# A change to a kernel

A Trainium2 kernel in Tile. Each change is traced through the code before it is run; then its result is given, and at the end why.

## The inputs

From the reference program:

~~~python
D_MODEL = 1024
BATCH = 1
SEQ = 1024
DEPTH = 2
DEC_BATCH = 1
DEC_SEQ = 32
PAST_LEN = 128
CHUNK = 64
N_A = DEPTH // 2
N_B = DEPTH - N_A
D_MIX = D_MODEL
CONV_W = 3
N_HEADS = 16
HEAD_DIM = D_MODEL // N_HEADS
D_ATT = N_HEADS * HEAD_DIM
D_FF = 2816
Q_BLOCK = 128
EPS = 1e-6
kernel_name = "yoco_shortconv_fox_convffn_step"
_drawn_inputs = setup_inputs
def setup_inputs(seed: int = 0) -> dict:
    key = jax.random.key(seed)
    ks = jax.random.split(key, 24)
    f32 = jnp.float32
    nrm = lambda k, shape, s: jax.random.normal(k, shape, f32) * s
    gain = lambda k, shape: 1.0 + 0.01 * jax.random.normal(k, shape, f32)
    w_kv = nrm(ks[9], (D_MODEL, 2 * D_ATT + N_HEADS), D_MODEL ** -0.5)
    w_kv = w_kv.at[:, 2 * D_ATT:].multiply(0.1)
    return {
        "x_prompt": nrm(ks[0], (BATCH, SEQ, D_MODEL), 1.0),
        "x_sample": nrm(ks[1], (DEC_BATCH, DEC_SEQ, D_MODEL), 1.0),
        "state_conv_a": nrm(ks[2], (N_A, DEC_BATCH, CONV_W - 1, D_MIX), 1.0),
        "state_ffn_conv": nrm(ks[3], (DEPTH, DEC_BATCH, CONV_W - 1, 2 * D_FF), 1.0),
        "cache_k": nrm(ks[4], (DEC_BATCH, PAST_LEN, N_HEADS, HEAD_DIM), 1.0),
        "cache_v": nrm(ks[5], (DEC_BATCH, PAST_LEN, N_HEADS, HEAD_DIM), 1.0),
        "cache_logf": jax.nn.log_sigmoid(4.0 + 0.1 * jax.random.normal(ks[6], (DEC_BATCH, PAST_LEN, N_HEADS), f32)),
        "a_norm": gain(ks[7], (N_A, D_MODEL)),
        "w_a_in": nrm(ks[8], (N_A, D_MODEL, 3 * D_MIX), D_MODEL ** -0.5),
        "a_conv_w": nrm(ks[10], (N_A, CONV_W, D_MIX), CONV_W ** -0.5),
        "w_a_out": nrm(ks[11], (N_A, D_MIX, D_MODEL), D_MIX ** -0.5),
        "kv_norm": gain(ks[12], (D_MODEL,)),
        "w_kv": w_kv,
        "b_f": 4.0 + 0.1 * jax.random.normal(ks[13], (N_HEADS,), f32),
        "b_norm": gain(ks[14], (N_B, D_MODEL)),
        "w_q": nrm(ks[15], (N_B, D_MODEL, D_ATT), D_MODEL ** -0.5),
        "w_o": nrm(ks[16], (N_B, D_ATT, D_MODEL), D_ATT ** -0.5),
        "ffn_norm": gain(ks[17], (DEPTH, D_MODEL)),
        "w_ffn_up": nrm(ks[18], (DEPTH, D_MODEL, 2 * D_FF), D_MODEL ** -0.5),
        "ffn_conv_w": nrm(ks[19], (DEPTH, CONV_W, 2 * D_FF), CONV_W ** -0.5),
        "w_ffn_down": nrm(ks[20], (DEPTH, D_FF, D_MODEL), D_FF ** -0.5),
        "final_norm": gain(ks[21], (D_MODEL,)),
    }
def setup_inputs(seed=0):
    import zlib
    import numpy as np
    out = dict(_drawn_inputs(seed))
    spreads = {}
    factors = {'cache_logf': 200.0,
     'a_norm': 3.829,
     'kv_norm': 157.76,
     'b_norm': 200.0,
     'ffn_norm': 26.765,
     'final_norm': 163.425,
     'cache_k': 29.063,
     'cache_v': 37.474}
    for name, (base, spread) in spreads.items():
        noise = np.random.default_rng([zlib.crc32(name.encode()), seed]).standard_normal(out[name].shape)
        drawn = base * np.exp(spread * noise) if base else spread * noise
        out[name] = __import__('jax').numpy.asarray(drawn.astype(out[name].dtype))
    for name, factor in factors.items():
        out[name] = (out[name] * factor).astype(out[name].dtype)
    return out
~~~

## The kernel

This version passes the check below. Parts that the changes do not touch are left out, as marked.

~~~python
from contextlib import ExitStack, contextmanager
from itertools import zip_longest
import numpy as np
import concourse.bass as bass
import concourse.bacc as bacc
import concourse.tile as tile
from concourse import mybir
from concourse.bass_utils import run_bass_kernel_spmd
from concourse.masks import make_identity
F32 = mybir.dt.float32
BF = mybir.dt.bfloat16
F32R = mybir.dt.float32r
AF = mybir.ActivationFunctionType
OP = mybir.AluOpType
D = 1024
SEQ = 1024
DEC = 32
PAST = 128
HEADS = 16
HD = 64
DFF = 2816
EPS = 1e-6
TT = SEQ + DEC
S0 = SEQ
PAD = 2
TC = TT + PAD
CA = ((0, 384), (384, 768), (768, TT))
LO, HI = slice(0, 64), slice(64, 128)
HALF = ((LO, HI), (HI, LO))
CH = ((0, 352), (352, 704), (704, TT))
HALVES = ((0, TT // 2), (TT // 2, TT))
HB = TT // 2
QB = HB // 2
SIDE = TT // 12
WID = TT + 2 * PAD
ENDS = tuple((i, i + TT // 4) for i in range(0, TT, TT // 4))
NK = D // 128
NF = DFF // 128
NP = HEADS // 2
SLOTS = 20
UPSLOTS = 14
NEG = -3.0e38
ORDER = (0, 2, 1, 3)
BANKS = dict(d=(3, 512), s=(2, 1024), o=(1, 512))
UPBANKS = dict(d=(2, 512), p=(3, 1024))
WIDE = ''.join(t * n for t, (n, _) in BANKS.items())
AHEAD = 30
MATMULS = 6
def spread(c, before, less=0):
    cut = [(max(c[0], a), min(c[1], b), i) for i, (a, b) in enumerate(((0, SEQ), (SEQ, TT)), 1)]
    if not before:
        return [(slice(*c), slice(*c))]
    return [(slice(a, b), slice(a + i * before - less, b + i * before - less)) for a, b, i in cut if a < b]
class InOrder:
    def __init__(self, tc, engine):
        self.tc, self.engine = tc, engine
    def __getattr__(self, name):
        f = getattr(self.engine, name)
        return lambda *a, **k: self.tc.keep_in_program_order(f(*a, **k))
class Strict:
    def __init__(self, tc, nc):
        self.nc = nc
        self.tensor, self.vector, self.scalar = (InOrder(tc, e) for e in (nc.tensor, nc.vector, nc.scalar))
    def __getattr__(self, name):
        return getattr(self.nc, name)
class Net:
    def __init__(self, ctx, tc, a):
        self.tc, self.nc, self.a = tc, tc.nc, a
        self.xp = ctx.enter_context(tc.tile_pool(name="xp", bufs=3 * NK))
        self.wp = ctx.enter_context(tc.tile_pool(name="wp", bufs=4))
        self.cp = ctx.enter_context(tc.tile_pool(name="cp", bufs=1))
        self.sm = ctx.enter_context(tc.tile_pool(name="sm", bufs=2))
        self.dr = ctx.enter_context(tc.tile_pool(name="dr", bufs=1, space=bass.MemoryType.DRAM))
        self.wide = True
        self.turn = 0
        self.xd = [[self.dr.tile([128, HB], F32, name=f"xd{m}{i}") for i in range(2)] for m in range(NK)]
        self.last = []
# ... lines 78 to 80 left out
    def strict(self):
        nc, self.nc = self.nc, Strict(self.tc, self.nc)
        yield
        self.nc = nc
    def at(self, steps, fn):
        self.due.setdefault(self.step + steps, []).append(fn)
    def job(self, fn, cost=0.5, wait=0, label=None):
        self.jobs.append((self.step + wait, cost, fn, label))
    def until(self, label):
        while label and any(j[3] == label for j in self.jobs):
            self.jobs.pop(0)[2]()
    def tick(self, room=1.0):
        self.step += 1
        for fn in self.due.pop(self.step, ()):
            fn()
        while self.jobs and room > 0 and self.jobs[0][0] <= self.step:
            _, cost, fn, _ = self.jobs.pop(0)
            fn()
            room -= cost
    def finish(self):
        while self.due:
            self.tick(0)
        for _, _, fn, _ in self.jobs:
            fn()
        self.jobs = []
    def keep(self, name, shape=None, dt=F32):
        return self.xp.tile(shape or [128, TT], dt, name=name, tag="x")
    def slot(self, name, shape=None, dt=F32, tag="slot", bufs=None):
        return self.ph.tile(shape or [128, TT], dt, name=name, tag=tag, **({"bufs": bufs} if bufs else {}))
    def temp(self, name):
        return self.slot(name, None, F32, *self.temps)
    @contextmanager
    def phase(self, bufs, temps=("slot", None), banks=BANKS):
        self.temps, self.banks, self.rtag = temps, banks, ("slot", None) if temps[0] == "slot" else ("rs", 1)
        with (self.tc.tile_pool(name="ph", bufs=bufs) as self.ph,
              self.tc.tile_pool(name="ps", bufs=1, space=bass.MemoryType.PSUM) as self.ps):
            yield
    def spilled(self, m):
        return zip(self.xd[m], (slice(*c) for c in HALVES))
    def spill(self, x, m):
        for d, cs in self.spilled(m):
            self.nc.sync.dma_start(d, x[m][:, cs])
    def load(self, x, m):
        x[m] = self.keep(f"x{m}")
        for d, cs in self.spilled(m):
            self.nc.sync.dma_start(x[m][:, cs], d)
    def bank(self, tag):
        n, w = self.banks[tag]
        return self.ps.tile([128, w], F32, name="pb_" + tag, tag=tag, bufs=n)
    def dbank(self):
        if not self.wide or self.banks is UPBANKS:
            return self.bank("d")
        tag = WIDE[self.turn % len(WIDE)]
        self.turn += 1
        return self.bank(tag)
    def spare(self):
        return "o" if "o" in self.banks else "d"
    def singles(self, but=()):
        tags = [(t, w) for t, (n, w) in self.banks.items() if t not in but for _ in range(n)]
        while True:
            for tag, w in tags[-1:] + tags[:-1]:
                t = self.bank(tag)
                for i in range(0, w, 512):
                    yield t[:, i:i + 512]
    def const(self, name, src, shape):
        t = self.cp.tile(shape, F32, name=name)
        self.nc.sync.dma_start(t, src)
        return t
    def consts(self):
        nc, a = self.nc, self.a
        self.gain = self.const("gain", a["gains"], [128, 6, NK])
        self.kq = self.cp.tile([128, 2, NK], F32, name="kq")
        nc.vector.tensor_copy(self.kq[:, 0], self.gain[:, 2])
        nc.vector.tensor_scalar(self.kq[:, 1], self.gain[:, 3], HD ** -0.5, None, op0=OP.mult)
        self.ident = self.cp.tile([128, 128], F32, name="ident")
        make_identity(nc, self.ident)
        self.ones = self.cp.tile([128, 128], F32, name="ones")
        nc.vector.memset(self.ones, 1.0)
        self.epst = self.cp.tile([128, 1], F32, name="epst")
        nc.vector.memset(self.epst, EPS)
    def staged(self, src, raw=None):
        nc = self.nc
        raw = raw or self.wp.tile([128, NK, 128], F32, name="wraw", bufs=1)
        nc.sync.dma_start(raw, src.rearrange("p (k c) -> p k c", c=128))
        h, l = (self.wp.tile([128, NK, 128], F32R, name=n, tag="w") for n in ("wh", "wl"))
        self.ready.append((h, l))
        yield
        self.nc.scalar.activation(h, raw, AF.Copy)
        yield
        self.nc.vector.tensor_sub(l, raw, h.bitcast(F32))
        yield
    def weights(self, src, gain=None, keep=False, cuts=((0, 8),)):
        nc = self.nc
        raw = self.wp.tile([128, NK, 128], F32, name="wraw", bufs=1)
        src = src.rearrange("p (k c) -> p k c", c=128)
# ... lines 176 to 182 left out
        h, l = (self.keep(n, [128, NK, 128], F32R) if keep else self.wp.tile([128, NK, 128], F32R, name=n, tag="w")
# ... lines 184 to 187 left out
        return h, l
    def split(self, src, name, gain=None, keep=True, cuts=((slice(0, TT), slice(0, TT)),)):
        nc = self.nc
        h, l = ((self.keep if keep else self.slot)(name + i, dt=F32R) for i in "hl")
        for d, p in cuts:
            if gain is None:
                self.high = nc.scalar.activation(h[:, d], src[:, p], AF.Copy)
                nc.vector.tensor_sub(l[:, d], src[:, p], h[:, d].bitcast(F32))
            else:
                self.high = nc.scalar.activation(h[:, d], src[:, p], AF.Copy, scale=gain)
                nc.vector.scalar_tensor_tensor(l[:, d], src[:, p], gain, h[:, d].bitcast(F32),
                                               op0=OP.mult, op1=OP.subtract)
        return h, l
    def chain(self, ps, w, xs, c, ks=None):
        nc = self.nc
        n = len(xs)
        for i in ks or range(n):
            (xh, xl), (wh, wl) = xs[i], w[i]
            nc.tensor.matmul(ps, wh, xh[:, c[0]:c[1]], start=(i == 0), stop=False)
            nc.tensor.matmul(ps, wh, xl[:, c[0]:c[1]], start=False, stop=False)
            nc.tensor.matmul(ps, wl, xh[:, c[0]:c[1]], start=False, stop=(i == n - 1))
    def start(self, acc, fresh):
        self.acc, self.fresh, self.raws, self.rs = acc, fresh, [], None
    def outer(self, w, xs, cuts):
        ps = [self.dbank()[:, :c[1] - c[0]] for c in cuts]
        for k in range(NK):
            for t, c in zip(ps, cuts):
                self.chain(t, w, xs, c, range(k, k + 1))
        return ps
    def unit(self, src, xs, dst, before=0):
        nc = self.nc
        h, l = self.ready.pop(0) if self.ready else self.weights(src)
# ... lines 220 to 234 left out
    def settle(self):
        for r, c in self.rstd(self.acc):
            for t, before in self.raws:
                for p, d in spread(c, before):
                    self.nc.vector.tensor_mul(t[:, d], t[:, d], r[:, p.start - c[0]:p.stop - c[0]])
    def square_add(self, x, acc, m, hurry=False):
        nc = self.nc
        n = x.shape[-1]
        if m == 0:
            nc.scalar.activation(acc, x, AF.Square)
            return lambda: None
        sq = self.temp("sq")[:, :n]
        nc.scalar.activation(sq, x, AF.Square)
        return lambda: (nc.vector if hurry or m == NK - 1 else nc.gpsimd).tensor_add(acc, acc, sq)
    def rstd(self, acc, cuts=CH):
        out = self.rs = self.slot("rstd", None, F32, *self.rtag)
        for c in cuts:
            for _ in self.rstd_steps(acc, out, c):
                pass
            yield out[:, slice(*c)], c
    def rstd_steps(self, acc, out, c, own=False):
        nc = self.nc
        cs, n = slice(*c), (c[1] - c[0]) // SIDE
        def bank():
            return self.bank(self.spare()) if own else self.dbank()
        ps = bank()[:SIDE, :n]
# ... lines 261 to 263 left out
        e, w, r = (self.sm.tile([SIDE, n], F32, name="n" + k, tag="n" + k, bufs=2) for k in "ewr")
        nc.scalar.activation(e, ps, AF.Sqrt, bias=self.epst[:SIDE], scale=1.0 / D)
# ... lines 266 to 274 left out
        yield
        ps = bank()[:, :c[1] - c[0]]
        nc.tensor.matmul(ps, self.ones[:SIDE], dg.rearrange("p n c -> p (n c)"), start=True, stop=True)
        nc.scalar.activation(out[:, cs], ps, AF.Copy)
        yield
    def diag(self, shape):
        return self.temp("dg")[:SIDE, :shape[1] * SIDE].rearrange("p (n c) -> p n c", c=SIDE)
    def tokenwise(self, weight, acts, x, scale, units=(), lag=False):
        g, hurry = len(acts), not units
        banks, wide = self.singles(self.spare()), self.singles()
        acc, out = self.keep("acc"), self.keep("rstd")
        def add(ps, m, c, cs):
            self.nc.vector.tensor_add(x[m][:, cs], x[m][:, cs], ps)
            self.at(1, self.square_add(x[m][:, cs], acc[:, cs], m, hurry or c is ENDS[-1]))
            if not hurry:
                i = c[0] // HB
                self.nc.sync.dma_start(self.xd[m][i][:, c[0] - i * HB:c[1] - i * HB], x[m][:, cs])
        self.b = {n: [None] * (NK // 2) for n in ("11", "12", "21", "22", "t1", "t2", "t3", "t4")}
        for c in ENDS:
            cs, n = slice(*c), c[1] - c[0]
            early = [next(wide)[:, :n] for _ in range(NK)] if lag and c is ENDS[0] else []
            for m, ps in enumerate(early):
                self.chain(ps, weight(m), acts, c, range(g - 1))
            if c is ENDS[-1]:
                for i, u in enumerate(units):
                    w = self.staged(u, self.keep("wr", [128, NK, 128]) if i else None)
                    next(w)
                    for k in range(2):
                        self.at(3 + 3 * i + k, lambda w=w: next(w))
                for m in range(2 if units else 0):
                    for k, f in enumerate(self.part(x, 0, m)):
                        self.at(NK - 2 + m + k, f)
            for m in range(NK):
                ps = early[m] if early else next(banks)[:, :n]
                self.chain(ps, weight(m), acts, c, range(g - 1, g) if early else None)
                self.tick()
                self.at(1, lambda ps=ps, m=m, c=c, cs=cs: add(ps, m, c, cs))
            steps = self.rstd_steps(acc, out, c, True)
            for k in range(3):
# ... lines 314 to 325 left out
    def part(self, x, i, m):
        n = "21"[m < NK // 2] + "12"[i]
        def high():
            src = x[m][:, slice(*HALVES[i])]
            t = self.b[n][m % (NK // 2)] = (self.slot if n == "12" else self.keep)("b", [128, 2, HB], F32R)
            self.nc.scalar.activation(t[:, 0], src, AF.Copy)
        def low():
            t = self.b[n][m % (NK // 2)]
            self.nc.vector.tensor_sub(t[:, 1], x[m][:, slice(*HALVES[i])], t[:, 0].bitcast(F32))
        return high, low
    def normalise(self, x, gain):
        def one(m, c, r):
            xc = x[m][:, slice(*c)]
            self.nc.vector.scalar_tensor_tensor(xc, xc, self.gain[:, gain, m:m + 1], r, op0=OP.mult, op1=OP.mult)
        def f(c, r):
            return [lambda m=m: one(m, c, r) for m in range(NK)]
        return f
    def result(self, x):
        per = 2
        def some(m, c, r):
            nc, cs, n = self.nc, slice(*c), c[1] - c[0]
            y = self.keep("y", [128, per, n])
            for i in range(per):
                gain = self.gain[:, 5, m + i:m + i + 1]
                if c is ENDS[-1] and m + per < NK:
                    nc.vector.scalar_tensor_tensor(y[:, i], x[m + i][:, cs], gain, r, op0=OP.mult, op1=OP.mult)
                else:
                    nc.scalar.activation(y[:, i], x[m + i][:, cs], AF.Copy, scale=gain)
                    nc.gpsimd.tensor_mul(y[:, i], y[:, i], r)
            nc.sync.dma_start(self.a["o_y"][m:m + per, :, cs].rearrange("m p c -> p m c"), y)
        def f(c, r):
            return [lambda m=m: some(m, c, r) for m in range(0, NK, per)]
        return f
    def resident(self, units):
        ws = [self.weights(u, keep=i > 1) for i, u in enumerate(units)]
        return lambda m: [tuple(t[:, m % 2 * 4 + k] for t in ws[m // 2]) for k in range(4)]
    def halo(self, u, st):
        v = bass.AP(tensor=u.tensor, offset=u.offset, ap=[u.ap[0], [SEQ + PAD, 2], [1, PAD]])
        self.nc.gpsimd.tensor_copy(v, st.rearrange("p (a b) -> p a b", b=2))
    def tail(self, dst, u):
        v = bass.AP(tensor=u.tensor, offset=u.offset + SEQ, ap=[u.ap[0], [PAD + DEC, 2], [1, PAD]])
        self.nc.gpsimd.tensor_copy(dst.rearrange("p (a b) -> p a b", b=2), v)
    def conv(self, u, w):
        y = self.tap(u, w)
        self.taps(y, u, w, 1)
        self.taps(y, u, w, 2)
        return y
    def tap(self, u, w):
        y = self.slot("y", [128, TC])
        self.nc.scalar.activation(y, u[:, 0:TC], AF.Copy, scale=w[:, 0:1])
        return y
    def taps(self, y, u, w, i):
        self.nc.vector.scalar_tensor_tensor(y, u[:, i:i + TC], w[:, i:i + 1], y, op0=OP.mult, op1=OP.add)
    def down(self, units, acts, x, done=None, lag=False):
        for _ in self.down_steps(units, acts, x, done, lag):
            pass
    def down_steps(self, units, acts, x, done=None, lag=False):
        nc, g = self.nc, len(acts)
        tiles, early = {}, {}
        banks = self.singles() if lag else iter(self.dbank, None)
        def wt(i):
            if i // 8 not in tiles:
                tiles[i // 8] = self.weights(units[i // 8])
            h, l = tiles[i // 8]
            return h[:, i % 8], l[:, i % 8]
        def some(m, c, ks=None):
            ps = early.setdefault((m, c), None)
            if ps is None:
                ps = early[m, c] = next(banks)[:, :c[1] - c[0]]
            self.chain(ps, [wt(m * g + k) for k in range(g)], acts, c, ks)
            return ps
# ... lines 397 to 399 left out
        for m in range(NK):
            for c in CH:
# ... lines 402 to 405 left out
                yield
    def normed(self, x, name, gain, first=False):
        acc = (self.slot if first else self.keep)("acc")
        parts = {}
        def f(m, c=(0, TT)):
            if self.late_square(x[m], acc, m, c):
                return
            parts[m] = self.split(x[m], name, None if gain is None else self.gain[:, gain, m:m + 1],
                                  cuts=[(slice(*c),) * 2 for c in (CH if first and m == 0 else ((0, TT),))])
            if c[0] == 0 or m < NK - 1:
                with self.tc.issue_after(self.high.ins):
                    self.square_add(x[m], acc, m)()
        return f, acc, parts
    def late_square(self, x, acc, m, c):
        if m == NK - 1 and c != (0, TT):
            self.square_add(x[:, c[0]:c[1]], acc[:, c[0]:c[1]], m)()
        return c[1] < TT
    def begin(self, x, early, late):
        k2, b = NK // 2, self.b
        us = [self.slot("u", [128, WID]) for _ in range(2)]
        one, two = (slice(*c) for c in HALVES)
        orders = tuple(range(NK)), tuple(k + i for k in range(k2) for i in (0, k2))
        def made(n, k, src):
            def high():
                near = n in ("t2", "t4") or n == "t3" and k < 2
                t = b[n][k] = (self.keep if near else self.slot)("b", [128, 2, HB], F32R)
                self.nc.scalar.activation(t[:, 0], src, AF.Copy)
            def low():
                t = b[n][k]
                self.nc.vector.tensor_sub(t[:, 1], src, t[:, 0].bitcast(F32))
            return high, low
        def first(k):
            p = x[k]
            self.nc.vector.tensor_sub(p[:, one], p[:, two], p[:, one])
        def second(k):
            p, q = x[k], x[k + k2]
            self.nc.vector.tensor_sub(p[:, two], q[:, two], p[:, two])
            self.nc.vector.tensor_sub(q[:, two], q[:, two], p[:, one])
        def third(k):
            q = x[k + k2]
            self.nc.vector.tensor_sub(q[:, one], q[:, two], q[:, one])
        t1 = [made("t1", k, x[k][:, one]) for k in range(k2)]
        t2 = [made("t2", k, x[k + k2][:, two]) for k in range(k2)]
        t3 = [made("t3", k, x[k][:, two]) for k in range(k2)]
        t4 = [made("t4", k, x[k + k2][:, one]) for k in range(k2)]
        for i in range(2):
            c = HALVES[i]
            ps = [self.bank("p").rearrange("p (q c) -> p q c", q=2) for _ in us]
            for n, m in enumerate(orders[i]):
                if i == 0:
                    for j in range(n + 2 if n == 0 else n + 3, min(n + 4, NK)):
                        for k, f in enumerate(self.part(x, 0, j)):
                            self.at(1 + k, f)
                    if n >= 5:
                        self.norms(x, orders[1][2 * n - 10:2 * n - 8])
                elif n < 1:
                    self.norms(x, orders[1][6:8])
                t = b["21"[m < k2] + "12"[i]][m % k2]
                for p, (h, l) in zip(ps, self.ready):
                    w = (h[:, m], l[:, m])
                    for q in range(2):
                        cq = slice(q * QB, (q + 1) * QB)
                        for z, (f, g) in enumerate(((0, 0), (0, 1), (1, 0))):
                            self.nc.tensor.matmul(p[:, q, :QB], w[f], t[:, g, cq], start=(n == 0 and z == 0),
                                                  stop=(n == NK - 1 and z == 2), skip_group_check=True)
                if i and n == 4 or not i and n == 0:
                    next(early)
                self.tick(0.4 if i == 0 or n < 2 else 0.7)
                if i and n % 2:
                    k = n // 2
                    self.job(lambda k=k: first(k), 0.7)
                    self.job(t1[k][0], 0)
                    if k:
                        self.job(t1[k - 1][1], 0.7)
            for u, p in zip(us, ps):
                if i == 0:
                    self.nc.scalar.activation(u[:, PAD:PAD + HB].rearrange("p (q c) -> p q c", q=2), p[:, :, :QB],
                                              AF.Copy)
                else:
                    for d, q, s in self.cuts():
                        self.nc.scalar.activation(u[:, d], p[:, q, s], AF.Copy)
        self.ready = []
        self.job(t1[-1][1], 0.7, label="t1")
        for k in range(k2 + 1):
            if k < k2:
                self.job(lambda k=k: second(k), 1.4)
                self.job(t2[k][0], 0)
            if k:
                self.job(t2[k - 1][1], 0.7, label="t2")
        order = (2, 3, 0, 1)
        for k, last in zip(order + (None,), (None,) + order):
            if k is not None:
                self.job(t3[k][0], 0)
            if last is not None:
                self.job(t3[last][1], 0.7, label="t3")
        for k in range(k2 + 1):
            if k < k2:
                self.job(lambda k=k: third(k), 0.7)
                self.job(t4[k][0], 0)
            if k:
                self.job(t4[k - 1][1], 0.7, label="t4")
        todo = late(us)
        for i in (0, 4, 1, 2, 3, 5, 6, 7):
            cost, f = todo[i]
            self.job(f, cost)
        return b, us
    def norms(self, x, ms):
        for m in ms:
            self.at(1, self.norm[m])
        for j, m in enumerate(ms):
            for k, f in enumerate(self.part(x, 1, m)):
                self.at(1 + j + k, f)
    def cuts(self):
        a, n = HB + PAD, SEQ - HB - QB
        return ((slice(a, a + QB), 0, slice(0, QB)), (slice(a + QB, a + QB + n), 1, slice(0, n)),
                (slice(WID - DEC, WID), 1, slice(n, QB)))
    def pipeline(self, n, group, make, down, done):
        acts, pend = [], None
        first = n % group
        groups = [list(range(first))] if first else []
        groups += [list(range(i, i + group)) for i in range(first, n, group)]
        for gi, g in enumerate(groups):
            mine = []
            for j, i in enumerate(g):
                mine.append(make(i))
                if j == 0 and pend and not (gi == len(groups) - 1):
                    down(*pend, None)
                    pend = None
# ... lines 534 to 537 left out
    def convs(self, state, taps, n):
        t = self.slot("cv", [128, 11, n], F32, "cv", 1)
        st, cw, out = (t[:, i:j].rearrange("p i n -> p (i n)").rearrange("p (n i) -> p n i", n=n)
                       for i, j in ((0, 4), (4, 7), (7, 11)))
        self.nc.sync.dma_start(st, state)
        self.nc.sync.dma_start(cw, taps)
        return st, cw, out
    def mixer(self, x, parts, after):
# ... lines 546 to 563 left out
        def down(gi, acts, after):
            units = a["w_out"][4 * gi:4 * gi + 4]
            if after:
                ws = self.resident(units)
                with self.strict():
                    self.tokenwise(ws, acts, x, after, self.first(0))
            else:
                self.down(units, acts, x)
        self.pipeline(NK, 4, make, down, after)
        nc.sync.dma_start(a["o_conv_a"], out)
    def block(self, src, i):
        t = self.slot("wr", [128, NK // 2, 128], F32, "wr", 5)
        self.nc.sync.dma_start(t, src.rearrange("p (k c) -> p k c", c=128)[:, i * 4:i * 4 + 4])
        return t
    def operand(self, src, keep=False):
        nc, shape = self.nc, [128, 2, NK // 2, 128]
        t = self.keep("wk", shape, F32R) if keep else self.wp.tile(shape, F32R, name="wb", tag="w")
        nc.scalar.activation(t[:, 0], src, AF.Copy)
        nc.vector.tensor_sub(t[:, 1], src, t[:, 0].bitcast(F32))
        return t
    def product(self, ps, w, b, begin=True, end=True):
        nc = self.nc
        for q in range(2):
            cs = slice(q * QB, (q + 1) * QB)
            for k, t in enumerate(b):
                for n, (i, j) in enumerate(((0, 0), (0, 1), (1, 0))):
                    nc.tensor.matmul(ps[:, q, :QB], w[:, i, k], t[:, j, cs], start=(begin and k == 0 and n == 0),
                                     stop=(end and k == len(b) - 1 and n == 2), skip_group_check=True)
    def pair(self, top, low, b, us, near=False, engine=None):
        u = (self.keep if near else self.slot)("u", [128, WID])
        v = self.slot("u", [128, WID])
        us += [u, v]
        mid = self.slot("mid", [128, HB], F32, "mid", 2)
        a11, a12, a21, a22 = self.block(top, 0), self.block(top, 1), self.block(low, 0), self.block(low, 1)
        s1, s2, s3 = (self.slot("ws", [128, NK // 2, 128], F32, "ws", 3) for _ in range(3))
        banks, ops = {}, {}
        def two(t):
            return t.rearrange("p (q c) -> p q c", q=2)
        m, c11, u3 = two(mid), two(u[:, PAD:PAD + HB]), two(v[:, PAD:PAD + HB])
        def operand(i, src, *sums):
            def add():
                for op, dst, x, y in sums:
                    getattr(engine or self.nc.gpsimd, "tensor_" + op)(dst, x, y)
            def split(keep=False):
                ops[i] = self.operand(src, keep)
            return add, split
        def product(i, bank, n, begin=True):
            def f():
                if begin:
                    banks[bank] = two(self.bank("p"))
                self.product(banks[bank], ops[i], b[n], begin=begin)
            return f
        def got(bank):
            return banks[bank][:, :, :QB]
        return (
            (*operand(0, a11), product(0, "p", "11"), lambda: self.nc.scalar.activation(m, got("p"), AF.Copy)),
            (*operand(1, s2, ("add", s1, a21, a22), ("sub", s2, s1, a11)), product(1, "q", "t2"),
             lambda: self.nc.vector.tensor_add(m, m, got("q"))),
            (*operand(2, a12), product(2, "p", "21", False), lambda: self.nc.scalar.activation(c11, got("p"), AF.Copy)),
            (*operand(3, s3, ("sub", s3, a11, a21)), product(3, "q", "t3"),
             lambda: self.nc.vector.tensor_add(u3, m, got("q"))),
            (*operand(4, s1), product(4, "r", "t1"), lambda: self.late(v, u3, got("r"))),
            (*operand(5, a22), product(5, "q", "t4"), lambda: self.nc.vector.tensor_sub(u3, u3, got("q"))),
            (*operand(6, s2, ("sub", s2, a12, s2)), product(6, "r", "22", False), lambda: self.late(u, m, got("r"))),
        )
    def first_pair(self, top, low, b, us):
        todo = self.pair(top, low, b, us, engine=self.nc.vector)
        later = todo[4][3]
        todo = [todo[i] for i in (0, 4, 2, 1, 3, 5, 6)]
        yield
        todo[3][0]()
        for _, operand, _, _ in todo[:2]:
            operand(True)
        todo[4][0]()
        yield
        for i, (_, _, product, evict) in enumerate(todo):
            self.until({1: "t1", 3: "t2", 4: "t3", 5: "t4"}.get(i))
            product()
            self.tick(1.4)
            if i + 2 < len(todo):
                if i + 3 == len(todo):
                    todo[-1][0]()
                todo[i + 2][1]()
            if i != 1:
                evict()
            if i == 4:
                later()
            yield
    def late(self, dst, src, ps):
        for d, q, s in self.cuts():
            self.nc.vector.tensor_add(dst[:, d], src[:, q, s], ps[:, q, s])
    def first(self, l):
        return [self.a["w_up"][l, i] for i in (0, NF)]
    def ffn(self, l, x, done):
        a, nc = self.a, self.nc
        later = []
        st, cw, out = self.convs(a["st_f"][l], a["cw_f"][l], 2 * NF)
        def act(t, g, v):
            y = {}
            def taps(i, u, t):
                self.halo(u, st[:, t])
                self.tail(out[:, t], u)
                y[i] = self.tap(u, cw[:, t])
            def last():
                self.nc.vector.tensor_mul(y[1], y[1], y[0])
                h = (self.slot if t % 2 else self.keep)("acth", dt=F32R)
                low = self.slot("actl", dt=F32R)
                for d, p in spread((0, TT), PAD, PAD):
                    self.nc.scalar.activation(h[:, d], y[1][:, p], AF.Copy)
                    self.nc.vector.tensor_sub(low[:, d], y[1][:, p], h[:, d].bitcast(F32))
                acts.append((h, low))
            todo = ((1.0, lambda: taps(0, g, t)),
                    (1.3, lambda: self.taps(y[0], g, cw[:, t], 1)),
                    (1.3, lambda: self.taps(y[0], g, cw[:, t], 2)),
                    (0.3, lambda: self.nc.scalar.activation(y[0], y[0], AF.Silu)),
                    (1.0, lambda: taps(1, v, NF + t)),
                    (1.3, lambda: self.taps(y[1], v, cw[:, NF + t], 1)),
                    (1.3, lambda: self.taps(y[1], v, cw[:, NF + t], 2)),
                    (2.5, last))
            return todo
        acts = []
        for t in range(1, NF):
            if t == 1:
                with self.strict():
                    early = self.first_pair(a["w_up"][l, 1], a["w_up"][l, NF + 1], self.b, later)
                    b, us = self.begin(x, early, lambda us: act(0, *us))
                    for _ in early:
                        pass
                self.finish()
                for _, f in act(1, *later):
                    f()
                fill, n, at, many, lag = iter(()), 0, 0, 4 * NK, 10
                continue
            if t % 2 == 0 and t < NF - 2:
                for _ in fill:
                    pass
                fill, acts, n, at = self.stream(a["w_down"][l, t - 2:t], acts), [], many, -lag
            us = []
            for todo in self.pair(a["w_up"][l, t], a["w_up"][l, NF + t], b, us, t == 2):
                for f in todo:
                    f()
                at += 1
                while n and (many - n) * (14 - lag) < at * many:
                    n -= 1
                    next(fill, None)
            for _, f in act(t, *us):
                f()
            if t % 2:
# ... lines 712 to 739 left out
    def masks(self):
        nc = self.nc
        jp = self.keep("jp", [128, 128], mybir.dt.int32)
        nc.gpsimd.iota(jp, pattern=[[1, 128]], base=0, channel_multiplier=-1)
        self.mask = self.slot("mask", [128, SEQ], BF, "mask", 1)
        nc.vector.memset(self.mask, 0.0)
        nc.vector.tensor_scalar(self.mask[:, SEQ - 128:], jp, 0.0, NEG, op0=OP.is_gt, op1=OP.mult)
# ... lines 747 to 749 left out
        raw = self.keep("wfr", [128, NK + 1, H])
        raw, bf = raw[:, :NK], raw[:, NK]
# ... lines 752 to 764 left out
        low = self.keep("zl", [H, TT])
# ... lines 766 to 775 left out
        ps = self.bank("s")[:, :nb * H].rearrange("p (b h) -> p b h", h=H)
# ... lines 777 to 802 left out
        for _ in range(3):
# ... lines 804 to 826 left out
        for src, dst, old in ((ek, self.kb, self.cb), (eq, self.qb, None)):
# ... lines 828 to 842 left out
    def scratch(self):
        self.kb, self.qb, self.cb, self.oh, self.ol = (
            self.dr.tile(shape, F32, name=n) for n, shape in (
                ("kbd", [HEADS, 4, TT]), ("qbd", [HEADS, 4, TT]), ("cbd", [HEADS, 4, PAST]),
                ("ohd", [NP, 128, TT]), ("old", [NP, 128, TT])))
    def put(self, dst, src, low=None):
        nc = self.nc
        hi = dst.rearrange("p b (x c) -> p b x c", c=64)[:, :, 0:4:3]
        lo = dst.rearrange("p b (x c) -> p b x c", c=64)[:, :, 1:3]
        v = src.rearrange("p b (x c) -> p b x c", c=64)
        nc.scalar.activation(hi, v, AF.Copy)
        (low or nc.vector).tensor_sub(lo, v, hi.bitcast(F32))
    def stacks(self, h):
        def new(name):
            return self.slot(name, None, F32R, "stk", 4) if h % 3 == 2 else self.keep(name, dt=F32R)
        return {"h": h, **{n: new(n) for n in ("ka", "kb", "qa", "qb")}}
    def fill(self, s, t, c):
        nc, cs, h = self.nc, slice(*c), s["h"]
# ... lines 861 to 863 left out
        low = nc.gpsimd if h else nc.vector
# ... lines 865 to 872 left out
    def rows(self, s):
        for n, src in (("kb", self.kb), ("qb", self.qb)):
            self.nc.sync.dma_start(s[n][64:68].bitcast(F32), src[s["h"]])
    def values(self, p, vp, v, c):
        nc = self.nc
        cs = slice(*c)
        nc.sync.dma_start(self.a["o_v"][p][:, cs], v)
        ps = self.bank("d")
# ... lines 881 to 892 left out
        raw = self.slot("craw", [128, 3, PAST], F32, "stage", 3)
# ... lines 894 to 903 left out
    def soften(self, blocks, rows):
        nc = self.nc
        nb = len(blocks)
        st = self.sm.tile([128, 6], F32, name="st", bufs=6)
        for i, (ps, m, prob) in enumerate(blocks):
# ... lines 909 to 911 left out
        for i, (ps, m, prob) in enumerate(blocks):
# ... lines 913 to 915 left out
        for i, (ps, m, prob) in enumerate(blocks):
# ... lines 917 to 936 left out
        order = self.order(s["h"])
# ... lines 938 to 944 left out
        def av(b, pt, n):
            for h in range(2):
                for kt in (2 * b, 2 * b + 1):
                    off = (kt - 2 * b) * 256
                    m = min(256, n - off)
                    nc.tensor.matmul(ob[:, 256 - m:], vt[:, kt], pt[:, h * 512 + off:h * 512 + off + m],
                                     start=(kt == 0 and h == 0), stop=(kt == 2 * j + 1 and h == 1),
                                     skip_group_check=True)
# ... lines 953 to 993 left out
    def sample(self, heads, s):
# ... lines 995 to 1007 left out
        ps = self.bank("d")
# ... lines 1009 to 1025 left out
        for i in range(2):
            self.join(heads[i]["h"], ob[:, i * DEC:(i + 1) * DEC], [S0], DEC)
    def order(self, h):
        return tuple(range(4)) if h == HEADS - 1 else ORDER
    def attend(self):
# ... lines 1031 to 1047 left out
        for cost in self.mix(*pend, self.acts[-1]):
            yield HEADS - 1, cost
    def gather(self, p, starts=None):
        nc = self.nc
        acts = [self.keep("act", dt=F32R) for _ in "hl"]
        for t, src in zip(acts, (self.oh, self.ol)):
            t = t.bitcast(F32)
            if starts is None:
                nc.sync.dma_start(t, src[p])
                continue
            nc.sync.dma_start(t[0:64], src[p][0:64])
            for cs in [slice(c, c + 256) for c in starts] + [slice(SEQ, TT)]:
                nc.sync.dma_start(t[64:128, cs], src[p][64:128, cs])
        return acts
    def weave(self, main, total, fillers):
        head, at, n = None, 0.0, 0
# ... lines 1064 to 1078 left out
    def attention(self, x, parts, after):
# ... lines 1080 to 1110 left out
        def keys(h):
            s = self.stacks(h)
            self.heads.append(s)
            s["v"] = self.vs[h // 2]
            yield from dense(a["w_kq"][h], (self.kq[:, 0], self.kq[:, 1]), lambda t, c: self.fill(s, t, c))
        def values(p):
            vp = self.vs[p] = self.slot("vp", [128, NK + 1, 256], F32R, "vp", 2)
            yield from dense(a["w_v"][p], (self.gain[:, 2],), lambda t, c: self.values(p, vp, t, c))
        def outs():
            with self.tc.issue_after(self.last[-3].ins):
                acts = [self.gather(p) for p in range(4)]
            for m in range(NK):
                with self.tc.issue_after(self.last[-1].ins):
                    self.load(x, m)
            self.acts = [self.gather(p) for p in range(4, 6)]
            yield from self.down_steps(a["w_o"][:4], acts, x)
        def mixed(h, vals, n):
            yield from keys(h)
            self.rows(self.heads[h])
            for _ in range(n):
                next(vals, None)
                yield
        half = {}
        def fillers(h):
            if h == HEADS - 1:
                return 3 * NK, outs()
            p = h // 2 + 1
            if p < NP and h % 2 == 0:
                half[p] = values(p)
            n = (4 if h % 2 else 8) if p < NP else 0
            return 12 + n, mixed(h + 1, half.get(p), n)
        def first():
            yield from values(0)
            yield from keys(0)
        for _ in zip_longest(first(), forget):
# ... lines 1146 to 1149 left out
        ws = self.resident(a["w_o"][4:])
# ... lines 1151 to 1165 left out
        f, acc, parts = net.normed(x, "x", 0, True)
# ... lines 1167 to 1171 left out
        f, acc, parts = net.normed(x, "x", None)
        def put_away(m, c):
            f(m, c)
            if c[1] == TT:
                net.spill(x, m)
# ... lines 1177 to 1182 left out
def cols(v):
    v = np.asarray(v)
    n = v.shape[-1] // 128
    return np.ascontiguousarray(np.moveaxis(v.reshape(v.shape[:-1] + (n, 128)), -1, 0))
def up_units(w):
    w = np.asarray(w)
    m = w.shape[1] // 128
    return np.ascontiguousarray(w.reshape(w.shape[0] // 128, 128, m, 128).transpose(2, 1, 0, 3)).reshape(m, 128, -1)
def down_units(w, sizes=(4, 4)):
    w = np.asarray(w)
    k = w.shape[0] // 128
    t = w.reshape(k, 128, w.shape[1] // 128, 128)
    out = []
    edges = np.cumsum((0,) + sizes)
    for i, j in zip(edges, edges[1:]):
        b = t[i:j].transpose(2, 0, 1, 3).reshape(-1, 128, 128)
        out.append(b.reshape(-1, 8, 128, 128).transpose(0, 2, 1, 3).reshape(-1, 128, 1024))
    return np.ascontiguousarray(np.concatenate(out))
def state(s):
    s = cols(s)
    return np.ascontiguousarray(np.concatenate([np.zeros_like(s), s], axis=1).transpose(0, 2, 1))
# ... lines 1204 to 1228 left out
OUTS = {
# ... lines 1230 to 1232 left out
def kernel(**inputs):
# ... lines 1234 to 1236 left out
    for n, v in ins.items():
        arrays[f"in_{n}"] = v
        args[n] = nc.dram_tensor(f"in_{n}", v.shape, mybir.dt.from_np(v.dtype), kind="ExternalInput").ap()
    for n, shape in OUTS.items():
        args[n] = nc.dram_tensor(f"out_{n}", shape, F32, kind="ExternalOutput").ap()
# ... lines 1242 to 1247 left out
    def tokens(v):
        t = v.reshape(-1, TT).T
        return c(t[:SEQ]), c(t[S0:])
    yp, ys = tokens(o["o_y"])
    kp, ks = tokens(o["o_k"])
# ... lines 1253 to 1262 left out
~~~

## The check

Each version is built for the chip and then run in the instruction-level simulator with its race detector on. The run must end, and the outputs must be finite and agree with the reference within bounds. A version can fail by a data race, a semaphore race, a deadlock, NaN or inf, wrong values, a read of memory that it has not written, or a refusal by the build. The simulator fills memory that was never written with NaN and refuses most reads of bytes that still belong to an earlier tile. Tile gives a tile its slot at its first write; tiles of one tag take their slots in the order in which the code first writes them, while other ready work may be reordered; a deadlock over slots is found when the kernel is built.

## Change 1, to the kernel above

~~~diff
--- before.py
+++ after.py
@@ -285,7 +285,7 @@
         acc, out = self.keep("acc"), self.keep("rstd")
         def add(ps, m, c, cs):
             self.nc.vector.tensor_add(x[m][:, cs], x[m][:, cs], ps)
-            self.at(1, self.square_add(x[m][:, cs], acc[:, cs], m, hurry or c is ENDS[-1]))
+            self.at(1, self.square_add(x[m][:, cs], acc[:, cs], m, hurry))
             if not hurry:
                 i = c[0] // HB
                 self.nc.sync.dma_start(self.xd[m][i][:, c[0] - i * HB:c[1] - i * HB], x[m][:, cs])
@@ -435,19 +435,13 @@
                 self.nc.vector.tensor_sub(t[:, 1], src, t[:, 0].bitcast(F32))
             return high, low
         def first(k):
-            p = x[k]
+            p, q = x[k], x[k + k2]
             self.nc.vector.tensor_sub(p[:, one], p[:, two], p[:, one])
+            self.nc.vector.tensor_sub(p[:, two], q[:, two], p[:, two])
         def second(k):
-            p, q = x[k], x[k + k2]
-            self.nc.vector.tensor_sub(p[:, two], q[:, two], p[:, two])
-            self.nc.vector.tensor_sub(q[:, two], q[:, two], p[:, one])
-        def third(k):
             q = x[k + k2]
+            self.nc.vector.tensor_sub(q[:, two], q[:, two], x[k][:, one])
             self.nc.vector.tensor_sub(q[:, one], q[:, two], q[:, one])
-        t1 = [made("t1", k, x[k][:, one]) for k in range(k2)]
-        t2 = [made("t2", k, x[k + k2][:, two]) for k in range(k2)]
-        t3 = [made("t3", k, x[k][:, two]) for k in range(k2)]
-        t4 = [made("t4", k, x[k + k2][:, one]) for k in range(k2)]
         for i in range(2):
             c = HALVES[i]
             ps = [self.bank("p").rearrange("p (q c) -> p q c", q=2) for _ in us]
@@ -470,13 +464,7 @@
                                                   stop=(n == NK - 1 and z == 2), skip_group_check=True)
                 if i and n == 4 or not i and n == 0:
                     next(early)
-                self.tick(0.4 if i == 0 or n < 2 else 0.7)
-                if i and n % 2:
-                    k = n // 2
-                    self.job(lambda k=k: first(k), 0.7)
-                    self.job(t1[k][0], 0)
-                    if k:
-                        self.job(t1[k - 1][1], 0.7)
+                self.tick(0.4)
             for u, p in zip(us, ps):
                 if i == 0:
                     self.nc.scalar.activation(u[:, PAD:PAD + HB].rearrange("p (q c) -> p q c", q=2), p[:, :, :QB],
@@ -485,28 +473,19 @@
                     for d, q, s in self.cuts():
                         self.nc.scalar.activation(u[:, d], p[:, q, s], AF.Copy)
         self.ready = []
-        self.job(t1[-1][1], 0.7, label="t1")
-        for k in range(k2 + 1):
-            if k < k2:
-                self.job(lambda k=k: second(k), 1.4)
-                self.job(t2[k][0], 0)
-            if k:
-                self.job(t2[k - 1][1], 0.7, label="t2")
-        order = (2, 3, 0, 1)
-        for k, last in zip(order + (None,), (None,) + order):
-            if k is not None:
-                self.job(t3[k][0], 0)
-            if last is not None:
-                self.job(t3[last][1], 0.7, label="t3")
-        for k in range(k2 + 1):
-            if k < k2:
-                self.job(lambda k=k: third(k), 0.7)
-                self.job(t4[k][0], 0)
-            if k:
-                self.job(t4[k - 1][1], 0.7, label="t4")
-        todo = late(us)
-        for i in (0, 4, 1, 2, 3, 5, 6, 7):
-            cost, f = todo[i]
+        sums = [(n, k, x[k + d][:, h]) for n, d, h in (("t1", 0, one), ("t2", k2, two), ("t3", 0, two), ("t4", k2, one))
+                for k in range(k2)]
+        for k in range(k2):
+            self.job(lambda k=k: first(k), 1.4)
+        for k in range(k2):
+            self.job(lambda k=k: second(k), 1.4)
+        todo = [made(*t) for t in sums]
+        for (high, _), (_, low) in zip(todo + [(None, None)], [(None, None)] + todo):
+            if high:
+                self.job(high, 0)
+            if low:
+                self.job(low, 0.7)
+        for cost, f in late(us):
             self.job(f, cost)
         return b, us
     def norms(self, x, ms):
@@ -589,7 +568,7 @@
                 for n, (i, j) in enumerate(((0, 0), (0, 1), (1, 0))):
                     nc.tensor.matmul(ps[:, q, :QB], w[:, i, k], t[:, j, cs], start=(begin and k == 0 and n == 0),
                                      stop=(end and k == len(b) - 1 and n == 2), skip_group_check=True)
-    def pair(self, top, low, b, us, near=False, engine=None):
+    def pair(self, top, low, b, us, near=False):
         u = (self.keep if near else self.slot)("u", [128, WID])
         v = self.slot("u", [128, WID])
         us += [u, v]
@@ -603,7 +582,7 @@
         def operand(i, src, *sums):
             def add():
                 for op, dst, x, y in sums:
-                    getattr(engine or self.nc.gpsimd, "tensor_" + op)(dst, x, y)
+                    getattr(self.nc.gpsimd, "tensor_" + op)(dst, x, y)
             def split(keep=False):
                 ops[i] = self.operand(src, keep)
             return add, split
@@ -626,29 +605,24 @@
             (*operand(5, a22), product(5, "q", "t4"), lambda: self.nc.vector.tensor_sub(u3, u3, got("q"))),
             (*operand(6, s2, ("sub", s2, a12, s2)), product(6, "r", "22", False), lambda: self.late(u, m, got("r"))),
         )
-    def first_pair(self, top, low, b, us):
-        todo = self.pair(top, low, b, us, engine=self.nc.vector)
-        later = todo[4][3]
-        todo = [todo[i] for i in (0, 4, 2, 1, 3, 5, 6)]
+    def plain(self, top, low, b, us):
+        us += [self.slot("u", [128, WID]) for _ in range(2)]
+        raw = [[self.block(src, i) for i in range(2)] for src in (top, low)]
         yield
-        todo[3][0]()
-        for _, operand, _, _ in todo[:2]:
-            operand(True)
-        todo[4][0]()
+        w = [[self.operand(t, True) for t in raw[0]]]
         yield
-        for i, (_, _, product, evict) in enumerate(todo):
-            self.until({1: "t1", 3: "t2", 4: "t3", 5: "t4"}.get(i))
-            product()
-            self.tick(1.4)
-            if i + 2 < len(todo):
-                if i + 3 == len(todo):
-                    todo[-1][0]()
-                todo[i + 2][1]()
-            if i != 1:
-                evict()
-            if i == 4:
-                later()
-            yield
+        for i in (1, 0):
+            for j, u in enumerate(us):
+                ps = self.bank("p").rearrange("p (q c) -> p q c", q=2)
+                for k in range(2):
+                    self.product(ps, w[j][k], b["12"[k] + "12"[i]], begin=k == 0, end=k == 1)
+                    self.tick(2.1)
+                    if len(w) < 2:
+                        w.append([self.operand(t) for t in raw[1]])
+                for d, q, s in self.cuts() if i else ((slice(PAD, PAD + QB), 0, slice(0, QB)),
+                                                      (slice(PAD + QB, PAD + HB), 1, slice(0, QB))):
+                    self.nc.scalar.activation(u[:, d], ps[:, q, s], AF.Copy)
+                yield
     def late(self, dst, src, ps):
         for d, q, s in self.cuts():
             self.nc.vector.tensor_add(dst[:, d], src[:, q, s], ps[:, q, s])
@@ -685,7 +659,7 @@
         for t in range(1, NF):
             if t == 1:
                 with self.strict():
-                    early = self.first_pair(a["w_up"][l, 1], a["w_up"][l, NF + 1], self.b, later)
+                    early = self.plain(a["w_up"][l, 1], a["w_up"][l, NF + 1], self.b, later)
                     b, us = self.begin(x, early, lambda us: act(0, *us))
                     for _ in early:
                         pass
~~~

### Trace

1. The hunks in diff order.
 - `tokenwise.add`: the `square_add` accumulation for the last token quarter moves from VectorE to GpSimd for `m < NK - 1`. Buffers: `acc`, `sq`.
 - `begin`, `first`/`second`/`third`: the same four subtractions on `x`, regrouped into two functions. The `t1`..`t4` lists go.
 - `begin`, loop: every tick gets room 0.4, and no jobs are queued inside the loop.
 - `begin`, tail: jobs become four `first`, four `second`, then sixteen `made` pairs in the order t1, t2, t3, t4, each with k = 0..3. `late(us)` runs in natural order. Tags: "x" (pool `xp`) and "slot".
 - `pair`: the `engine` argument goes; GpSimd is always used.
 - `first_pair` becomes `plain`: direct products, tags "slot", "wr", "x" (two `wk`), "w", and PSUM tag "p".
 - `ffn`: calls `plain`.

2. Is the arithmetic of the sums unchanged? Take p = x[k] with halves x11, x12, and q = x[k+4] with halves x21, x22.
 - `first` gives p.one = x12 - x11, then p.two = x22 - x12.
 - `second` gives q.two = x22 - p.one, then q.one = q.two - x21.
 - The old three functions give the same four values. In `first`, p.two is overwritten only after p.one has consumed it, and q.two is still x22 then.
 - The `sums` tuples pick p.one, q.two, p.two and q.one for t1 to t4, matching the removed lists. The values hold.

3. Does `plain` compute the right product? `w[j][k]` holds block k of the contraction for output j, and `b["12"[k] + "12"[i]]` is row block k, token half i. `part` names its tiles `"21"[m < NK // 2] + "12"[i]`, the same convention.
 - k = 0 begins and k = 1 ends each PSUM group.
 - `w[1]` is appended after the first product (j = 0, k = 0), before j = 1 needs it.
 - Half 1 is evicted through `cuts()`, and half 0 goes to PAD..PAD+HB, as in `begin`.
 - The b tiles are separate copies, so overwriting `x` in place does not disturb them. This closes.

4. Does the generator match its callers? `begin` calls `next(early)` at i = 0, n = 0 (raw blocks loaded) and at i = 1, n = 4 (`w[0]` made). `for _ in early` drains the other four yields. The four raw blocks fit "wr", which has 5 buffers. For `w[1]`, two "w" buffers come free once `begin` has used its four staged tiles. This is consistent.

5. When do the jobs run? All are queued at the end of `begin`; `plain`'s eight ticks of room 2.1 run the `first`, `second` and `made` jobs.
 - Ticks 1 and 2 run two `first` each; ticks 3 and 4 run two `second` each.
 - Ticks 5 to 8 run about four `made` each.
 - t1 falls around tick 5, t2 around tick 6, then t3 and t4.

6. Question: does tag "slot" have room? Writers: `us` 2, `plain`'s `us` 2, "12" parts 4, t1 4, and t3 for k = 2, 3. That is 14, the value of `UPSLOTS`; the phase call that would use it is not printed. "12" has its last reader in `plain` at i = 1, j = 1, k = 0, before tick 3, so its four slots return before t1 starts. No growth over the old demand is visible.

7. Question: does tag "x" have room? The pool is `bufs=3 * NK`, that is 24. The line that decides which made tiles use it is unchanged: `near = n in ("t2", "t4") or n == "t3" and k < 2`. Live "x" tiles when the jobs begin:
 - `x[0..7]`: 8. `load` makes them through `self.keep`, as in `outs`, which feeds the second layer.
 - b "11", "21" and "22": 4 each, 12 in all. `part` uses `self.slot` only for "12". They stay live, because every later `pair` reads b["11"], b["21"] and b["22"].
 - `wk`: 2, from `operand(t, True)`, read last at i = 0, j = 0.
 The sum is 22, leaving 2. Tokenwise's `acc`, `rstd` and `wr` are transient and can only worsen the count.

8. The t2 highs by hand.
 - t2[0] and t2[1] take the two free slots.
 - t2[2] and t2[3] take the `wk` slots. The last readers of those are the products before tick 6, which depend on no later ScalarE work, so they do come free.
 - Now 8 + 12 + 4 = 24 slots are taken.
 - The t2 tiles are live too, read by `product(1, "q", "t2")` of each later pair.

9. Next in the new order is t3[0], a `keep` tile and the 25th. Which of the 24 can be released first?
 - `x[0]` to `x[3]` have their `two` half still to be read by t3[0] to t3[3].
 - `x[4]` to `x[7]` have their `one` half still to be read by t4[0] to t4[3].
 - The other 16 are read by `pair` at t = 2 onward.
 So no tile can leave before t3[0] is written. Its high is `nc.scalar.activation(t[:, 0], src, AF.Copy)`, which needs a slot first.

10. Can t3[2] or t3[3] run ahead? They use "slot" tiles, and their completion would free `x[2]` and `x[3]`. But the calls run under `strict()`, where `keep_in_program_order` wraps ScalarE and VectorE instructions, and `sums` lists k = 0 before k = 2. t3[2]'s high is behind t3[0]'s on ScalarE, so the release is out of reach.

11. Check of the count against the version that passes. It held the same 24 after t2 (its two `wk` went to products 0 and 4), but it had `order = (2, 3, 0, 1)`.
 - t3[2] and t3[3] went to "slot", which freed `x[2]` and `x[3]` for t3[0] and t3[1].
 - Those freed `x[0]` and `x[1]` for t4[0] and t4[1], and `x[4]` onward served the rest.
 The count of 24 agrees with that chain, and the diff removes the order it rests on.

12. Remaining places. The GpSimd `tensor_add` on `acc` touches only SBUF, which is legal, and Tile orders it against the `m == NK - 1` add on VectorE. The pair sums on GpSimd also use SBUF operands only. The lines of `ffn`, `mixer` and `build` that are left out are not needed for the cycle, since `load`, `part`, `made` and `plain` are printed.

13. Weighing. The sums and products are sound, and no unordered access was found. The slot cycle does not depend on schedule: t3[0] waits for an "x" slot, every holder waits on t3[0] or on work after it, and ScalarE order bars the way round. The forecast is a deadlock over the slots of tag "x", found when the kernel is built.

Verdict before the run: it deadlocks (chance of passing: 4 in 100).

### Result

The version deadlocked.

~~~text
DeadlockException: Deadlock detected!
Tile wraw_11850 (needed by I-11851, InstDMACopy from kernel.py::177) is waiting for a slot of tag 'wraw' (without tag= or offset=, a tile's tag is its name) of pool 'wp' (bufs=1); all of that tag's slots are held by wraw_11746.
Tile b_3971 (needed by I-3972, InstActivation from kernel.py::59) is waiting for a slot of tag 'x' of pool 'xp' (bufs=24); all of that tag's slots are held by b_3408, b_3430, b_3501, b_3503, b_3528, b_3551, b_3570, b_3586, b_3620, b_3641, b_3666, b_3686, b_3935, b_3962, b_3965, b_3968, x0_99, x1_100, x2_101, x3_102, x4_103, x5_104, x6_105, x7_106.
Tile pb_p_4137 (needed by I-4138, InstMatmult from kernel.py::569) is waiting for a slot of tag 'p' of pool 'ps' (bufs=3); all of that tag's slots are held by pb_p_3899, pb_p_3976, pb_p_4106.
Tile ws_4345 (needed by I-4434, InstTensorTensor from kernel.py::585) is waiting for a slot of tag 'ws' (without tag= or offset=, a tile's tag is its name) of pool 'ph' (bufs=3); all of that tag's slots are held by ws_4101, ws_4343, ws_4344.
Tile wb_4282 (needed by I-4283, InstActivation from kernel.py::560) is waiting for a slot of tag 'w' of pool 'wp' (bufs=4); all of that tag's slots are held by wb_4134, wb_4192, wb_4221, wb_4252.
Tile wr_4572 (needed by I-4573, InstDMACopy from kernel.py::555) is waiting for a slot of tag 'wr' (without tag= or offset=, a tile's tag is its name) of pool 'ph' (bufs=5); all of that tag's slots are held by wr_4335, wr_4337, wr_4339, wr_4341, wr_4464.
If the tiles on a line above must be live at the same time, raise bufs= for their tag or give some of them another tag.
  line 1216, in kernel: with tile.TileContext(nc, schedule_with_timeline_sim=True) as tc, ExitStack() as ctx:
~~~

## Trying a fix

Steps 9 to 11 found it: `b_3971` is `t3[0]`, and the 24 slots of `x` hold sixteen `b` tiles and `x0` to `x7`. The repair must put `t3[2]` and `t3[3]` first in `sums`; their "slot" tiles then free `x[2]` and `x[3]`.

~~~diff
--- before.py
+++ after.py
@@ -475,5 +475,5 @@
         self.ready = []
         sums = [(n, k, x[k + d][:, h]) for n, d, h in (("t1", 0, one), ("t2", k2, two), ("t3", 0, two), ("t4", k2, one))
-                for k in range(k2)]
+                for k in ((2, 3, 0, 1) if n == "t3" else range(k2))]
         for k in range(k2):
             self.job(lambda k=k: first(k), 1.4)
~~~

`x[2]` and `x[3]` now serve `t3[0]` and `t3[1]`, then `x[0]` and `x[1]` serve `t4[0]` and `t4[1]`, and `x[4]` and `x[5]` the last two; every low that frees a slot precedes the high that takes it. Tag "x" ends at 22 before the first `acth`. Tag "slot" holds 10 of the likely 14 at that point. The other waits look like consequences of the stall; a second cycle in left-out lines remains the risk. Chance of passing: 88 in 100.

The patched version passed the check.

The run passed: the one reordered line is enough for the check to find no cycle, on "x" or on any other tag, and no race. The patched version was not run on a chip. The patch cures the fault and keeps the rest of the change. It gives up only the ascending order within t3. "first in `sums`" is too strong: t1 and t2 still stand ahead, and `t3[2]` and `t3[3]` lead only the t3 entries.

## Why change 1 failed

The rule comes from the code and the message: a slot returns only after the last access to its tile, so the accesses that release a slot must be able to finish without the first write that takes it. Under the program order of `strict()`, they must not stand behind that write on its engine or depend on work behind it. Before the change, `order = (2, 3, 0, 1)` gave that: the two t3 tiles outside the full tag were written first.

On a chip. The build stops while the instructions are being ordered, so no program exists and nothing reaches a chip.

The trace in hindsight. Steps 7 to 10 decided it, and they hold. The result settles the doubt of step 7, that transient tiles might change the count: no acc, rstd, wr or wk tile is among the holders. It also bears out step 8, since both `wk` tiles had been released. That the "slot" tag has room (step 6) rested on a phase call not printed; the message names no wait on that tag, and the patched version built without one. Step 11 named the protection that the diff removed; the patched version restores it within t3 alone, which also shows that the other waiting tags needed no repair of their own.

To carry over. When a change reorders jobs that share a full tile tag under enforced program order, count the live tiles at each first write and check that the accesses which release a slot can finish without waiting on that write, whether through engine order or through data.
